# A change to a kernel

A Trainium2 kernel in raw Bass. Each change is traced through the code before it is run; then its result is given, and at the end why.

## The inputs

From the reference program:

~~~python
D_MODEL = 2048
BATCH = 1
SEQ = 256
DEPTH = 1
LRU_WIDTH = D_MODEL
LRU_BLOCKS = 16
LRU_BLOCK_DIM = LRU_WIDTH // LRU_BLOCKS
LRU_C = 8.0
CONV_WIDTH = 4
CONV_LEFT = 2
N_HEADS = 16
N_KV_HEADS = 4
HEAD_DIM = 128
GROUP = N_HEADS // N_KV_HEADS
ATTN_WIDTH = N_HEADS * HEAD_DIM
KV_WIDTH = N_KV_HEADS * HEAD_DIM
WINDOW = 128
BLOCK = 128
ROPE_THETA = 500000.0
ROT_DIM = HEAD_DIM // 4
NORM_EPS = 1e-6
IN_SPLITS = (LRU_WIDTH, LRU_WIDTH, ATTN_WIDTH, KV_WIDTH, KV_WIDTH, ATTN_WIDTH, D_MODEL, D_MODEL)
IN_WIDTH = sum(IN_SPLITS)
DEPTH_2 = 2
MIX_WIDTH = D_MODEL
A_HEAD_DIM = 64
A_WIDTH = 3 * D_MODEL // 8
A_Q_HEADS = A_WIDTH // A_HEAD_DIM
A_KV_HEADS = A_Q_HEADS // 3
A_GROUP = A_Q_HEADS // A_KV_HEADS
A_KV_WIDTH = A_KV_HEADS * A_HEAD_DIM
ATTN_BLOCK = 128
ROT_DIM_2 = A_HEAD_DIM // 4
B_WIDTH = D_MODEL // 4
B_CONV_WIDTH = 31
C_HEAD_DIM = 128
C_HEADS = (MIX_WIDTH - A_WIDTH - B_WIDTH) // C_HEAD_DIM
C_WIDTH = C_HEADS * C_HEAD_DIM
C_CONV_WIDTH = 4
CHUNK = 64
def setup_inputs(seed=0):
    out = dict(first_inputs(seed))
    for name, value in second_inputs(seed + 1).items():
        if name != "x":
            out[name + "_2"] = value
    return out
def setup_inputs(seed=0):
    import zlib
    import numpy as np
    out = dict(_drawn_inputs(seed))
    spreads = {}
    factors = {'lru_b_r': 8.0,
     'lru_b_i': 8.0,
     'attn_sink': 8.0,
     'norm_post_w': 3.465,
     'norm_w_2': 4.269,
     'q_norm_w_2': 8.0,
     'k_norm_w_2': 8.0,
     'sinks_2': 5.041,
     'b_conv_b_2': 7.038,
     'b_ln_w_2': 8.0,
     'b_ln_b_2': 8.0,
     'b_pw_b_2': 8.0,
     'c_onorm_w_2': 7.333}
    for name, (base, spread) in spreads.items():
        noise = np.random.default_rng([zlib.crc32(name.encode()), seed]).standard_normal(out[name].shape)
        drawn = base * np.exp(spread * noise) if base else spread * noise
        out[name] = __import__('jax').numpy.asarray(drawn.astype(out[name].dtype))
    for name, factor in factors.items():
        out[name] = (out[name] * factor).astype(out[name].dtype)
    return out
~~~

## The kernel

This version passes the check below. Parts that the changes do not touch are left out, as marked.

~~~python
import math
from collections import namedtuple
from contextlib import ExitStack, contextmanager
import numpy as np
import concourse.bass as bass
from concourse import mybir
F32 = mybir.dt.float32
F32R = mybir.dt.float32r
I32 = mybir.dt.int32
ACT = mybir.ActivationFunctionType
ALU = mybir.AluOpType
AX_X = mybir.AxisListType.X
P = 128
D = 2048
T = 256
KT = D // P
# ... lines 17 to 29 left out
B_TILES = 4
TAPS_B = 31
C_HEADS, C_DIM, CHUNK = 6, 128, 64
# ... lines 33 to 140 left out
def chain(engine, sem, since=0):
# ... lines 142 to 165 left out
def round_chunk(act, k, s, since, c):
    act.wait_ge(s.xscaled, since.xscaled + c + 1)
    act.activation(k.xn_hi[:, chunk(c)], k.x_whole[:, chunk(c)], ACT.Copy).then_inc(s.chunked, 1)
def split_chunk(dve, k, s, since, c):
    dve.wait_ge(s.chunked, since.chunked + c + 1)
    dve.tensor_tensor(k.xn_lo[:, chunk(c)], k.x_whole[:, chunk(c)], k.xn_hi[:, chunk(c)].bitcast(F32), ALU.subtract).then_inc(s.normed, 1)
# ... lines 172 to 177 left out
class Ring:
    def __init__(self, k, s, first, ready=0, last=None, since=None):
        self.k, self.s, self.first, self.ready, self.last = k, s, first, ready, last
        self.since = since or record(loaded0=0, loaded1=0, rounded=0, split=0, used=0)
# ... lines 182 to 219 left out
    def features(self, pe, n, out, x_hi, x_lo, each=None, whole=True):
        w_hi, w_lo = (w[:, n % SLOTS].rearrange("p (k f) -> p k f", k=KT) for w in (self.k.w_hi, self.k.w_lo))
        if whole:
            self.await_slot(pe, n)
        for kk in range(KT):
            if each is not None:
                each(kk)
            for j, (w, x) in enumerate(((w_hi, x_hi), (w_hi, x_lo), (w_lo, x_hi))):
                ins = pe.matmul(out, w[:, kk], x[:, kk], start=kk == 0 and j == 0, stop=kk == KT - 1 and j == 2)
        ins.then_inc(self.s.used, 1)
# ... lines 230 to 232 left out
        for kk in range(4):
# ... lines 234 to 252 left out
        for kk in range(8):
# ... lines 254 to 282 left out
def first_block(k, t):
    nc = k.nc
    z, aux = k.z, k.aux
    with phase(nc, "b1", B1_SEMS) as s:
        put, goto = k.put, k.goto
        ring = Ring(k, s, 0, 0, SLOTS_1 + SLOTS - 1)
# ... lines 289 to 299 left out
        S = [put(f"S{p}", [P, 2, 2, T]) for p in range(2)]
# ... lines 301 to 345 left out
        def tile(n):
            return z[n][:, 0:T]
# ... lines 348 to 355 left out
        with nc.Block() as block:
# ... lines 357 to 406 left out
            def _(act):
# ... lines 408 to 425 left out
                def round_x(c):
                    for j in range(4 * c, 4 * c + 4):
                        act.wait_ge(s.turned, j + 1)
                        act.activation(k.xn_hi[:, j], aux[j % 4][:, 0:T], ACT.Copy, scale=col(P1_NORM, j)).then_inc(s.xrounded, 1)
# ... lines 430 to 478 left out
                        act.wait_ge(s.conv, 8 * (i - 1) + 4 * b + 4)
                    else:
                        act.wait_ge(s.cleared, 1)
                    act.activation(padded[:, b, 2:2 + T], tile(b), ACT.Copy).then_inc(s.ucopied, 1)
                def round_y(i):
                    act.wait_ge(s.dsteps, 8 * i + 8)
                    act.activation(k.y_hi[:, 2 * i:2 * i + 2], y[:], ACT.Copy).then_inc(s.rounded_y, 1)
                for i in range(LRU_PASSES + 1):
                    n = 4 * i
                    if i:
                        gate_inputs(i - 1)
                        gates(i - 1)
                    ring.round(act, n + 3)
                    if i:
                        tanhs(i - 1)
                    ring.round(act, n + 4)
                    if i < LRU_PASSES:
                        input_copy(i, 0)
                        input_copy(i, 1)
                    if i:
                        exps_lru(i - 1)
                    else:
# ... lines 501 to 512 stand in the diff
                        round_y(i - 1)
                act.wait_ge(s.used, SLOT_K + 4)
                for m in range(2):
                    act.activation(q_tok[:, m], z[m][:, 0:Q], ACT.Copy).then_inc(s.kcopied, 1)
                ring.round(act, SLOT_V + 3)
                ring.round(act, SLOT_V + 4)
                for h in range(2):
                    act.wait_ge(s.kturned, h + 1)
                    act.activation(keys[:, 2 * h:2 * h + 2], both(aux[2 + h]), ACT.Copy).then_inc(s.keyed, 1)
                ring.round(act, SLOT_V + 5)
                ring.round(act, SLOT_V + 6)
                def exps(c, p):
                    act.wait_ge(soft[p], M * c + 5)
                    for h in range(2):
                        for b in range(2):
                            i = 2 * h + b
                            act.activation(S[p][:, h, b], S[p][:, h, b], ACT.Exp, bias=small[p][:, 1, i:i + 1],
                                           accum_out=small[p][:, 3, i:i + 1]).then_inc(exped[p], 1)
                    act.wait_ge(soft[p], M * c + 6)
                    act.activation(small[p][:, 4], small[p][:, 2], ACT.Exp).then_inc(exped[p], 1)
                def copy_weights(c, p):
                    act.wait_ge(flipped[p], c + 1)
# ... lines 535 to 597 left out
                def round_merged(c):
                    for j in range(4 * c, 4 * c + 4):
                        act.wait_ge(s.mturned, j + 1)
                        act.activation(k.xn_hi[:, j], aux[j % 4][:, 0:T], ACT.Copy).then_inc(s.mrounded, 1)
# ... lines 602 to 613 left out
                def squares_out(c):
# ... lines 615 to 617 left out
                    for m in range(2):
                        if c == 3 and m == 0:
                            act.wait_ge(s.out_half, 1)
                        elif c == 3:
# ... lines 622 to 638 left out
            def _(dve):
# ... lines 640 to 656 left out
                def split_x(c):
                    for j in range(4 * c, 4 * c + 4):
                        dve.wait_ge(s.xrounded, j + 1)
                        dve.scalar_tensor_tensor(out=k.xn_lo[:, j], in0=aux[j % 4][:, 0:T], scalar=col(P1_NORM, j),
                                                 in1=k.xn_hi[:, j].bitcast(F32), op0=ALU.mult, op1=ALU.subtract).then_inc(s.xsplit, 1)
# ... lines 662 to 714 left out
                def outputs_lru(i):
                    dve.wait_ge(s.dsteps, 8 * i + 6)
                    dve.tensor_tensor(gate_r[:, :, 0], gate_r[:, :, 0], gate_r[:, :, 1], ALU.add).then_inc(s.dsteps, 1)
                    dve.wait_ge(s.zcopied, 2 * i + 2)
                    dve.wait_ge(s.dsteps, 8 * i + 7)
                    dve.tensor_tensor(y[:], gate_r[:, :, 0], g_all[:], ALU.mult).then_inc(s.dsteps, 1)
                def split_y(i):
                    dve.wait_ge(s.rounded_y, i + 1)
                    dve.tensor_tensor(k.y_lo[:, 2 * i:2 * i + 2], y[:], k.y_hi[:, 2 * i:2 * i + 2].bitcast(F32),
                                      ALU.subtract).then_inc(s.ydone, 1)
                for i in range(LRU_PASSES + 1):
                    n = 4 * i
                    if i:
                        open_gates(i - 1)
                    ring.residual(dve, n + 3)
                    if i == 0:
                        link = chain(dve, s.chain)
                        link(lambda: dve.tensor_scalar(rate[:], params[:, P1_LAM:P1_LAM + 32], -1.0, None, ALU.mult))
                        link(lambda: dve.tensor_tensor(tmp[0][:], rate[:], params[:, P1_LAM:P1_LAM + 32], ALU.min))
                    ring.residual(dve, n + 4)
                    if i < LRU_PASSES:
                        convolve(i, 0)
# ... lines 737 to 743 stand in the diff
                        rlink(lambda: dve.tensor_copy(angle_1[:], pos_1[:]))
                        for m in range(2):
                            rlink(lambda: dve.tensor_tensor(angle_1[:, m], angle_1[:, m], rotary[:], ALU.mult))
# ... lines 747 to 753 stand in the diff
                        split_y(i - 1)
                    else:
                        dve.wait_ge(s.exped, 1)
                        softplus_tail(link, dve, rate[:], tmp[1][:], tmp[0][:], tmp[2][:])
                        link(lambda: dve.tensor_scalar(scale_a[:], rate[:], -8.0, None, ALU.mult))
                        link(lambda: dve.tensor_scalar(scale_t[:], rate[:], 4.0, None, ALU.mult))
                        dve.wait_ge(s.sink_in, 16)
                        for b in range(2):
                            dve.tensor_copy(sinks[:, :, b], sink_row[:]).then_inc(s.sinkready, 1)
                def rotate(m, sem, base):
                    q = q_tok[:, m].rearrange("p (h d) -> p h d", h=4)
                    cos = cos_1[:, m, None, :].to_broadcast([P, 4, ROT_1])
                    a, b = rope_a[:, m], rope_b[:, m]
                    dve.tensor_tensor(a, q[:, :, 0:32], cos, ALU.mult).then_inc(sem, 1)
                    dve.tensor_tensor(b[:, :, 0:16], q[:, :, 16:32], sin_1[:, m, None, 0:16].to_broadcast([P, 4, 16]), ALU.mult)\
                       .then_inc(sem, 1)
                    dve.tensor_tensor(b[:, :, 16:32], q[:, :, 0:16], sin_1[:, m, None, 16:32].to_broadcast([P, 4, 16]), ALU.mult)\
                       .then_inc(sem, 1)
                    dve.wait_ge(sem, base + 3)
                    dve.tensor_tensor(q[:, :, 0:32], a, b, ALU.add).then_inc(sem, 1)
                dve.wait_ge(s.rlooked, 3)
                for m in range(2):
# ... lines 776 to 870 left out
                def split_merged(c):
                    for j in range(4 * c, 4 * c + 4):
                        dve.wait_ge(s.mrounded, j + 1)
                        dve.tensor_tensor(k.xn_lo[:, j], aux[j % 4][:, 0:T], k.xn_hi[:, j].bitcast(F32), ALU.subtract)\
# ... lines 875 to 896 left out
                for c in range(4):
# ... lines 898 to 900 left out
                    elif c == 1:
# ... lines 902 to 916 left out
            def _(pe):
# ... lines 918 to 929 left out
                def first_rows(kk):
                    if kk == 12:
                        pe.wait_ge(s.split, 1)
                    elif kk % 4 == 0:
# ... lines 934 to 948 left out
                def second_rows(kk):
                    if kk == 12:
                        pe.wait_ge(s.split, 2)
                    elif kk % 4 == 0:
                        pe.wait_ge(s.second_split, kk // 4 + 1)
                for i in range(LRU_PASSES):
                    for b in range(2):
                        if i:
                            pe.wait_ge(s.ucopied, 2 * (i - 1) + b + 1)
                            ring.features(pe, 4 * i + b, tile(b), k.xn_hi, k.xn_lo)
                        else:
                            ring.features(pe, b, tile(b), k.xn_hi, k.xn_lo, (first_rows, second_rows)[b], False)
                    for b in range(2):
                        if i:
                            pe.wait_ge(s.zcopied, 2 * (i - 1) + b + 1)
                        ring.features(pe, 4 * i + 2 + b, tile(2 + b), k.xn_hi, k.xn_lo)
                    gates(i)
                pe.wait_ge(s.ucopied, 2 * LRU_PASSES)
                for w in range(4):
                    ring.tokens(pe, SLOT_K + w, w, pair(0), k.xn_hi, k.xn_lo)
# ... lines 969 to 978 left out
                for w in range(4):
                    ring.tokens(pe, SLOT_V + w, w, pair(1), k.xn_hi, k.xn_lo)
# ... lines 981 to 990 left out
                def flip(c, p):
                    pe.wait_ge(soft[p], M * c + 12)
                    for h in range(2):
                        for b in range(2):
                            for kb in range(2):
                                at = kb * T + b * P
                                ins = pe.transpose(aux[2 * p + h][:, at:at + P], S[p][:, h, b, kb * P:kb * P + P], k.ident[:])
                    ins.then_inc(flipped[p], 1)
# ... lines 999 to 1006 left out
                def finish_chunk(c, w):
                    if c < 0:
                        return
                    if w == 0:
                        flip(c, 0)
                    if w == 1:
                        mix(c, 0)
                        flip(c, 1)
                    if w == 2:
                        mix(c, 1)
                for c in range(4):
# ... lines 1018 to 1021 left out
                    for w in range(4):
                        ring.tokens(pe, n + w, w, pair(0), k.xn_hi, k.xn_lo)
                        finish_chunk(c - 1, w)
                    for j in range(4):
# ... lines 1026 to 1029 left out
                        ring.features(pe, n + 4 + j, tile(2 + j % 2), k.xn_hi, k.xn_lo)
# ... lines 1031 to 1042 left out
                for c in range(4):
                    if c == 1:
                        pe.wait_ge(s.silued, 16)
                    elif c:
                        pe.wait_ge(s.mlsig, 2 * (c - 1))
                    for w in range(4):
                        if c == 0 and w == 0:
                            pe.wait_ge(s.qcopied, 8)
                        ring.tokens(pe, SLOT_ML + 4 * c + w, w, pair(c), k.xn_hi, k.xn_lo)
# ... lines 1052 to 1061 left out
                for c in range(4):
# ... lines 1063 to 1066 left out
                    for w in range(4):
                        ring.tokens(pe, SLOT_MA + 4 * c + w, w, pair(c), k.xn_hi, k.xn_lo)
# ... lines 1069 to 1089 left out
                for c in range(4):
# ... lines 1091 to 1094 left out
                    for w in range(4):
                        if c == 0:
                            pe.wait_ge(s.msplit, 4 * w + 4)
                        if c < 3 or w < 3:
                            ring.tokens(pe, SLOT_OUT + 4 * c + w, w, pair(c), k.xn_hi, k.xn_lo)
                        else:
                            ring.last_tokens(pe, SLOTS_1 - 1, pair(3), k.xn_hi, k.xn_lo, s.out_half)
# ... lines 1102 to 1104 left out
LAYER_SEMS = (
# ... lines 1106 to 1114 left out
    "bsummed centred bsquared bsquares bstd bln lsig hid bmixed bsteps byrounded bylo "
    "rows grown prepared masked decays weighted ended gout "
# ... lines 1117 to 1121 left out
LAYER_COUNTS = {
# ... lines 1123 to 1126 left out
    "squared": 6, "fcopied1": 6, "std": 12, "yrounded1": 3, "bsquared": 4, "bstd": 2, "grown": 3, "lsig": 4, "decays": 6,
# ... lines 1128 to 1131 left out
    "centred": 4, "bln": 4, "masked": 12, "hid": 4, "bsteps": 4, "ended": 3, "gout": 6, "kscaled0": 2, "vscaled0": 2,
# ... lines 1133 to 1141 left out
SLOT_C, SLOT_KV, SLOT_Q, SLOT_ZA, SLOT_D, SLOT_ZB, SLOT_ZC, SLOT_OUT2 = 0, 8, 12, 18, 24, 42, 46, 52
# ... lines 1143 to 1149 left out
def delta_places():
    places = {(SLOT_ZC - 1, 6): ("kflip", 0), (SLOT_ZC - 1, 14): ("vflip", 0)}
    for i, step in enumerate(CHAINS):
        places[SLOT_ZC + TICK_K * i // KT, TICK_K * i % KT] = step
    for at, name, c in STATES:
        places[SLOT_ZC + at // KT, at % KT] = (name, c)
    return places
PLACES = delta_places()
# ... lines 1158 to 1160 left out
def layer_parts(k, t, s, layer):
# ... lines 1162 to 1164 left out
    H, G, B = C_HEADS, C_HEADS // 2, B_TILES
    PAD = TAPS_C - 1
    M = 13
    since = record(**{n: layer * count for n, count in LAYER_COUNTS.items()})
    ring = Ring(k, s, SLOTS_1 + layer * SLOTS_2, SLOTS - 1, SLOTS_2 + (SLOTS - 1 if more else 0), since)
# ... lines 1170 to 1175 left out
    cum, sc = put("cum", [P, 2, 2, H]), put("sc", [P, 4, 2, H])
# ... lines 1177 to 1196 left out
    chains = []
    for r in range(2):
        A, AT, X, U, XT = (put(f"{n}{r}", [P, H, CHUNK]) for n in ("A", "AT", "X", "U", "XT"))
        k_beta, v_beta, k_end = (put(f"{n}{r}", [P, H, P]) for n in ("k_beta", "v_beta", "k_end"))
# ... lines 1201 to 1204 left out
        chains.append(record(A=A, AT=AT, X=X, U=U, XT=XT, k_beta=k_beta, v_beta=v_beta, k_end=k_end, solved=solved, w_t=w_t))
# ... lines 1206 to 1217 left out
    S = [put(f"S{p}", [P, 2, 3 * P]) for p in range(2)]
    y_now = [put(f"y_now{p}", [P, T]) for p in range(2)]
    pw = put("pw", [P, B, B * P])
    padded_b = put("padded_b", [P, B, TAPS_B - 1 + T])
# ... lines 1222 to 1224 left out
    before, not_before = put("before", [P, CHUNK]), put("not_before", [P, CHUNK])
# ... lines 1226 to 1228 left out
    acc = put("acc", [P, B, T])
# ... lines 1230 to 1234 left out
    zb = put("zb", [P, B, T])
# ... lines 1236 to 1242 left out
    std, bstd = put("std", [P, 2, T]), put("bstd", [P, T])
    goto(k.feat_at + 12 * 4 * T)
    yb_now = put("yb_now", [P, B, T])
# ... lines 1246 to 1248 left out
    banks = ((aux[2], aux[3]), (aux[0], aux[1]))
    kflipped, kscaled, kended = (s.kflipped0, s.kflipped1), (s.kscaled0, s.kscaled1), (s.kended0, s.kended1)
    kflipped_since, kscaled_since, kended_since = (since.kflipped0, since.kflipped1), (since.kscaled0, since.kscaled1), (since.kended0, since.kended1)
# ... lines 1252 to 1271 left out
    def tile(n):
        return z[n][:, 0:T]
    def bank_of(n):
        return (n + 2) % 3 if n < SLOT_ZC else n % 2
# ... lines 1276 to 1283 left out
    def over(scalars, n, width):
        return scalars[:, :, None].to_broadcast([P, n, width])
    def six(bank):
        return bank[:, 0:H * CHUNK].rearrange("p (h t) -> p h t", h=H)
    def three(bank):
        return bank[:, 0:G * P].rearrange("p (g t) -> p g t", g=G)
# ... lines 1290 to 1318 left out
    def sync(sp):
# ... lines 1320 to 1339 left out
        for n in range(8, SLOTS_2 + 2 * SLOTS):
# ... lines 1341 to 1347 left out
            if n == SLOT_OUT2 + 3:
                sp.wait_ge(s.used, since.used + SLOT_OUT2)
                sp.wait_ge(s.bylo, since.bylo + B)
# ... lines 1351 to 1364 left out
    def scalar(act):
# ... lines 1366 to 1416 left out
        def query_in(j):
# ... lines 1418 to 1421 left out
            elif i == 1:
# ... lines 1423 to 1425 left out
            act.activation(q_raw[i % 2][:, j % 2], tile(bank_of(SLOT_Q + j)), ACT.Copy, scale=col(P2_QN)).then_inc(s.qcopied, 1)
            act.activation(q_sq[:, j % 2], tile(bank_of(SLOT_Q + j)), ACT.Square).then_inc(s.emptied, 1)
# ... lines 1428 to 1434 left out
        def open_a(j):
            act.wait_ge(s.used, since.used + SLOT_ZA + j + 1)
            act.activation(za[:, j], tile(bank_of(SLOT_ZA + j)), ACT.Silu).then_inc(s.emptied, 1)
# ... lines 1438 to 1484 left out
        def head_in(h, i):
# ... lines 1486 to 1493 left out
            act.activation(padded[:, i, PAD:PAD + T], tile(bank_of(n)), ACT.Copy).then_inc(s.copied, 1)
            w = P2_CCONV + 3 * H * (TAPS_C - 1) + 3 * h + i
            act.activation(conv[:, i], tile(bank_of(n)), ACT.Copy, scale=col(w)).then_inc(s.emptied, 1)
# ... lines 1497 to 1525 left out
        def decays(g):
            for n, decay in enumerate((before_decay, until_decay)):
                act.wait_ge(s.masked, since.masked + 4 * g + 2 * n + 2)
                act.activation(decay[:, :, 2 * g:2 * g + 2], decay[:, :, 2 * g:2 * g + 2], ACT.Exp).then_inc(s.decays, 1)
        def branch_squares():
            for b in range(B):
                act.wait_ge(s.centred, since.centred + b + 1)
                act.activation(wide[:, b], acc[:, b], ACT.Square).then_inc(s.bsquared, 1)
        def branch_root():
            act.wait_ge(s.bsquares, since.bsquares + 1)
            act.activation(bstd[:], z[3][:, 0:T], ACT.Ln, bias=k.eps[:], scale=1.0 / (B * P)).then_inc(s.bstd, 1)
            act.wait_ge(s.bstd, since.bstd + 1)
            act.activation(bstd[:], bstd[:], ACT.Exp, scale=-0.5).then_inc(s.bstd, 1)
        def branch_sigmoids():
            for b in range(B):
                act.wait_ge(s.bln, since.bln + b + 1)
                act.activation(wide[:, b], acc[:, b], ACT.Sigmoid, bias=col(P2_LNB + b)).then_inc(s.lsig, 1)
        def branch_round(b):
            act.wait_ge(s.bsteps, since.bsteps + b + 1)
            act.activation(k.y_hi[:, 6 + b], yb_now[:, (b + 2) % B], ACT.Copy).then_inc(s.byrounded, 1)
        for h in range(H):
# ... lines 1547 to 1554 left out
            if n == 27:
                act.wait_ge(s.scalars, since.scalars + 2)
                act.activation(sc[:, 0], cum[:, 0], ACT.Exp).then_inc(s.scexps, 1)
                act.activation(sc[:, 1], sc[:, 3], ACT.Exp).then_inc(s.scexps, 1)
# ... lines 1559 to 1577 left out
        def open_b(j):
# ... lines 1579 to 1581 left out
            act.activation(zb[:, j], tile(bank_of(SLOT_ZB + j)), ACT.Silu).then_inc(s.emptied, 1)
        def open_c(j):
            act.wait_ge(s.used, since.used + SLOT_ZC + j + 1)
            act.activation(zc[:, j], tile(bank_of(SLOT_ZC + j)), ACT.Silu).then_inc(s.emptied, 1)
        def end_keys(r):
            act.wait_ge(s.scalars, since.scalars + 3)
            for h in range(H):
                if h % 3 == 0:
                    act.wait_ge(kscaled[r], kscaled_since[r] + h // 3 + 1)
                bank = banks[r][h // 3]
                act.activation(chains[r].k_end[:, h], bank[:, P * (h % 3):P * (h % 3) + P], ACT.Copy, scale=sc[:, 1, r, h:h + 1])\
                   .then_inc(kended[r], 1)
        def turned_a(r):
            act.wait_ge(aturned[r], aturned_since[r] + 1)
            act.activation(chains[r].AT[:], six(banks[r][0]), ACT.Copy).then_inc(acopied[r], 1)
        def turned_x(r, level):
            act.wait_ge(xturned[r], xturned_since[r] + level - 1)
            act.activation(chains[r].XT[:], six(banks[r][1]), ACT.Copy).then_inc(xtdone[r], 1)
        def keep_solved(r):
            act.wait_ge(uu[r], uu_since[r] + 1)
            for e in range(2):
                act.activation(chains[r].solved[:, e], three(banks[r][e]), ACT.Copy).then_inc(ucopy[r], 1)
# ... lines 1604 to 1609 left out
            act.wait_ge(s.osq, since.osq + G * c + G)
            act.activation(drstd[:, c], dss[:, c], ACT.Ln, bias=k.eps[:], scale=1.0 / C_DIM).then_inc(s.orstd, 1)
            act.wait_ge(s.orstd, since.orstd + 2 * c + 1)
            act.activation(drstd[:, c], drstd[:, c], ACT.Exp, scale=-0.5).then_inc(s.orstd, 1)
        def evacuate(name, r):
            if name == "kflip":
                end_keys(r)
            elif name == "at":
                turned_a(r)
            elif name[:2] == "ux" and name != "ux1":
                turned_x(r, int(name[2]))
            elif name == "uu":
                keep_solved(r)
            elif name == "kv":
                root_outputs(r)
        ring.round(act, SLOT_ZB + 3)
        head_in(H - 1, 2)
        round_a(H - 1)
        silu_qk(H - 1)
        ring.round(act, SLOT_ZB + 4)
        grow(2)
        open_b(0)
        ring.round(act, SLOT_ZB + 5)
# ... lines 1633 to 1643 stand in the diff
                    ring.round(act, n + 3)
                    if n == SLOT_ZC:
                        open_b(3)
                        branch_round(0)
                        branch_round(1)
                    else:
                        open_c(n - SLOT_ZC - 1)
                    if n == SLOT_ZC + 1:
                        branch_round(2)
                        branch_round(3)
                if (n, kk) in PLACES:
                    evacuate(*PLACES[n, kk])
        open_c(H - 1)
        ring.round(act, SLOT_OUT2 + 3)
        ring.round(act, SLOT_OUT2 + 4)
        ring.round(act, SLOT_OUT2 + 5)
        for g in range(G):
            act.wait_ge(s.ygated, since.ygated + g + 1)
            at = 10 + 2 * g
            act.activation(k.y_hi[:, at:at + 2], o_gated[:, g % 2], ACT.Copy).then_inc(s.orounded, 1)
        def square(c):
            for m in range(2):
# ... lines 1666 to 1680 left out
    def vector(dve):
# ... lines 1682 to 1719 left out
        def tap(at):
# ... lines 1721 to 1725 left out
            for b in (first, first + 1):
                w = P2_BCONV + B * n + b
# ... lines 1728 to 1884 left out
        def branch_centre():
            dve.wait_ge(s.bsummed, since.bsummed + 1)
            for b in range(B):
                dve.scalar_tensor_tensor(out=acc[:, b], in0=z[3][:, 0:T], scalar=-1.0 / (B * P), in1=acc[:, b],
                                         op0=ALU.mult, op1=ALU.add).then_inc(s.centred, 1)
        def branch_norm():
            dve.wait_ge(s.bstd, since.bstd + 2)
            for b in range(B):
                dve.scalar_tensor_tensor(out=acc[:, b], in0=acc[:, b], scalar=col(P2_LNW + b), in1=bstd[:],
                                         op0=ALU.mult, op1=ALU.mult).then_inc(s.bln, 1)
        def branch_silu():
            for b in range(B):
# ... lines 1897 to 1899 left out
        def branch_gate(b):
# ... lines 1901 to 1904 left out
            dve.scalar_tensor_tensor(out=yb_now[:, (b + 2) % B], in0=aux[b // 2][:, T * (b % 2):T * (b % 2) + T], scalar=col(P2_PWB + b),
                                     in1=zb[:, b], op0=ALU.add, op1=ALU.mult).then_inc(s.bsteps, 1)
        def mask_rows(g):
            dve.wait_ge(s.prepared, since.prepared + 4)
            dve.wait_ge(s.grown, since.grown + g + 1)
            for decay, sign in ((before_decay, ALU.subtract), (until_decay, ALU.add)):
                for hf in range(2):
# ... lines 1912 to 1914 left out
                    dve.tensor_tensor(out, out, told, sign).then_inc(s.masked, 1)
        def scalars_in():
# ... lines 1917 to 1919 left out
            dve.tensor_tensor(sc[:, 3], cum[:, 1], cum[:, 0], ALU.subtract).then_inc(s.scalars, 1)
        def scalars_out():
            dve.wait_ge(s.scexps, since.scexps + 2)
            dve.wait_ge(s.gexped, since.gexped + 3)
            dve.tensor_tensor(sc[:, 2], sc[:, 0], beta[:], ALU.mult).then_inc(s.scalars, 1)
# ... lines 1925 to 1946 left out
            if h == 1:
                scalars_out()
            ring.residual(dve, n + 4)
            if h == 0:
                taps(4)
            convolve(h, 1)
            if n + 2 == 35:
                branch_norm()
            if h + 1 < H:
                soften(h + 1)
            ring.residual(dve, n + 5)
            if h == 0:
                taps(4)
            if h == 1:
                taps(3)
            if n + 2 == 38:
                branch_silu()
        norm(H - 2)
        open_heads(H - 1)
        ring.residual(dve, SLOT_ZB + 3)
        convolve(H - 1, 2)
        ring.residual(dve, SLOT_ZB + 4)
# ... lines 1969 to 1974 stand in the diff
            dve.wait_ge(s.ended, since.ended + g + 1)
            for i in range(2):
                q = qk[:, 2 * (2 * g + i)].rearrange("p (r t) -> p r t", r=2)
                there = grown[g][:].rearrange("p (r h) t -> p r h t", r=2)[:, :, i]
                dve.wait_ge(s.norm, since.norm + 2 * (2 * g + i) + 1)
# ... lines 1980 to 1994 stand in the diff
                scalars = over(beta[:, r, 3 * b:3 * b + 3], 3, P)
                dve.tensor_tensor(chains[r].v_beta[:, 3 * b:3 * b + 3], three(banks[r][b]), scalars, ALU.mult).then_inc(vscaled[r], 1)
        def decay_keys(r):
            ch = chains[r]
            dve.wait_ge(kk_done[r], kk_done_since[r] + 1)
            dve.wait_ge(s.weighted, since.weighted + 6)
            dve.tensor_tensor(ch.A[:], six(banks[r][0]), before_decay[:, r], ALU.mult).then_inc(amat[r], 1)
        def decay_queries(r):
            ch = chains[r]
            dve.wait_ge(qk_done[r], qk_done_since[r] + 1)
            dve.wait_ge(s.decays, since.decays + 6)
            dve.tensor_tensor(until_decay[:, r], six(banks[r][1]), until_decay[:, r], ALU.mult).then_inc(intra[r], 1)
            dve.wait_ge(amat[r], amat_since[r] + 1)
            dve.tensor_tensor(ch.X[:], ch.A[:], masks(levels[:, 0]), ALU.mult).then_inc(xdone[r], 1)
            dve.wait_ge(xdone[r], xdone_since[r] + 1)
            dve.tensor_tensor(ch.X[:], ch.X[:], masks(ident_c), ALU.add).then_inc(xdone[r], 1)
        def open_turned(r):
            ch = chains[r]
            dve.wait_ge(acopied[r], acopied_since[r] + 1)
            dve.tensor_tensor(ch.XT[:], ch.AT[:], masks(level_t), ALU.mult).then_inc(xtdone[r], 1)
            dve.wait_ge(xtdone[r], xtdone_since[r] + 1)
            dve.tensor_tensor(ch.XT[:], ch.XT[:], masks(ident_c), ALU.add).then_inc(xtdone[r], 1)
        def mask_product(r, level):
            dve.wait_ge(ux[r], ux_since[r] + level)
            dve.tensor_tensor(chains[r].U[:], six(banks[r][0]), masks(levels[:, level]), ALU.mult).then_inc(ucopied[r], 1)
        def add_product(r, level):
            ch = chains[r]
            dve.wait_ge(xx[r], xx_since[r] + level)
            if level < 5:
                dve.wait_ge(xdone[r], xdone_since[r] + level + 1)
                dve.tensor_tensor(ch.X[:], six(banks[r][0]), ch.X[:], ALU.add).then_inc(xdone[r], 1)
            else:
                dve.wait_ge(xtdone[r], xtdone_since[r] + 6)
                dve.tensor_tensor(ch.XT[:], six(banks[r][0]), ch.XT[:], ALU.add).then_inc(xtdone[r], 1)
        def keep_w(r):
            dve.wait_ge(ww[r], ww_since[r] + 1)
            for hf in range(2):
                dve.tensor_copy(chains[r].w_t[:, hf], six(banks[r][hf])).then_inc(wt[r], 1)
        def new_values(c):
            dve.wait_ge(s.ws, since.ws + c)
            dve.wait_ge(ucopy[c // 2], ucopy_since[c // 2] + 2)
            dve.tensor_tensor(vnew[:], chains[c // 2].solved[:, c % 2], three(aux[3]), ALU.subtract).then_inc(s.vnew, 1)
        def new_state(c):
            if c < 3:
                dve.wait_ge(s.kv, since.kv + c + 1)
            if c == 0:
                for o in range(2):
                    dve.tensor_copy(state[0][:, o::2], three(z[2 + o])).then_inc(s.sstate, 1)
            elif c < 3:
# ... lines 2044 to 2052 left out
            dve.tensor_copy(o_sb[c % 2][:], three(aux[2])).then_inc(s.ocopied, 1)
        def norm_outputs(c):
            dve.wait_ge(s.orstd, since.orstd + 2 * c + 2)
            dve.tensor_tensor(o_sb[c % 2][:], o_sb[c % 2][:], over(drstd[:, c], G, P), ALU.mult).then_inc(s.on, 1)
        def weigh_outputs(c):
            dve.wait_ge(s.oturned, since.oturned + c + 1)
            for o in range(2):
                dve.tensor_scalar(o_all[:, o::2, CHUNK * c:CHUNK * c + CHUNK], three(aux[0])[:, :, part_of(half_of(o, c))],
                                  col(P2_ONORM), None, ALU.mult).then_inc(s.osteps, 1)
        def evacuate(name, r):
            if name == "kflip":
                scale_keys(r)
            elif name == "vflip":
                scale_values(r)
            elif name == "kk":
                decay_keys(r)
            elif name == "qk":
                decay_queries(r)
            elif name == "at":
                open_turned(r)
            elif name[:2] == "ux":
                mask_product(r, int(name[2]))
            elif name[:2] == "xx":
                add_product(r, int(name[2]))
            elif name == "ww":
                keep_w(r)
                if r == 1:
                    norm_outputs(0)
            elif name == "ws":
                new_values(r)
                if r >= 2:
                    norm_outputs(r - 1)
            elif name == "kv":
                new_state(r)
            elif name == "tail":
                weigh_outputs(r)
        dve.wait_ge(s.levels_in, since.levels_in + 64)
        for kk in range(KT):
            if (SLOT_ZC - 1, kk) in PLACES:
                evacuate(*PLACES[SLOT_ZC - 1, kk])
        for n in range(SLOT_ZC, SLOT_OUT2):
            for kk in range(KT):
                if kk in (5, 7, 9, 11):
                    ring.residual_part(dve, n + 3, (kk - 5) // 2)
                if kk == 1 and n == SLOT_ZC:
                    grow_queries(1)
                    branch_gate(3)
                if kk == 1 and n == SLOT_ZC + 1:
                    grow_queries(2)
                if (n, kk) in PLACES:
                    evacuate(*PLACES[n, kk])
        ring.residual(dve, SLOT_OUT2 + 3)
        norm_outputs(3)
        ring.residual(dve, SLOT_OUT2 + 4)
        weigh_outputs(3)
        dve.wait_ge(s.emptied, since.emptied + 44)
        dve.wait_ge(s.osteps, since.osteps + 8)
        for g in range(G):
            if g == 2:
                dve.wait_ge(s.olo, since.olo + 1)
            dve.tensor_tensor(o_gated[:, g % 2], o_all[:, 2 * g:2 * g + 2], zc[:, 2 * g:2 * g + 2], ALU.mult).then_inc(s.ygated, 1)
            if g:
                at = 10 + 2 * g - 2
                dve.wait_ge(s.orounded, since.orounded + g)
                dve.tensor_tensor(k.y_lo[:, at:at + 2], o_gated[:, (g - 1) % 2], k.y_hi[:, at:at + 2].bitcast(F32), ALU.subtract)\
                   .then_inc(s.olo, 1)
# ... lines 2119 to 2121 left out
        def add(c):
            if c < 3:
                dve.wait_ge(s.used, since.used + SLOT_OUT2 + OUT_LAST[c] + 1)
            for m in range(2):
                if c == 3 and m == 0:
                    dve.wait_ge(s.out_half, since.out_half + 1)
                elif c == 3:
# ... lines 2129 to 2141 left out
    def tensor(pe):
# ... lines 2143 to 2164 left out
        for j in range(B):
            if j >= 2:
                pe.wait_ge(s.opened, since.opened + j - 1)
            ring.features(pe, 2 * j, tile(2 - 2 * (j % 2)), k.raw_hi, k.raw_lo, None if j else first_rows)
            ring.features(pe, 2 * j + 1, tile(3 - 2 * (j % 2)), k.raw_hi, k.raw_lo)
# ... lines 2170 to 2173 left out
        for b in range(2):
            ring.features(pe, SLOT_KV + b, tile(2 + b), k.xn_hi, k.xn_lo, None if b else normed_rows)
        pe.wait_ge(s.opened, since.opened + 4)
        ring.halves(pe, SLOT_KV + 2, 0, (tile(0), tile(1)), k.xn_hi, k.xn_lo)
# ... lines 2178 to 2182 left out
        ring.halves(pe, SLOT_KV + 3, 1, (tile(0), tile(1)), k.xn_hi, k.xn_lo)
        def turn_queries(i):
            pe.wait_ge(s.qcopied, since.qcopied + 2 * i + 2)
            pe.wait_ge(s.emptied, since.emptied + 4 + 2 * i + 2)
            if i:
                pe.wait_ge(s.roped, since.roped + 4 * i)
            else:
                pe.wait_ge(s.kroped, since.kroped + 4)
            pe.matmul(aux[0][:, 0:2 * T], turn[:], q_raw[i % 2][:], start=True, stop=True).then_inc(s.qturned, 1)
            pe.matmul(aux[1][:, 0:2 * T], k.blocks[:], q_sq[:], start=True, stop=True).then_inc(s.qturned, 1)
        def narrow():
            pe.wait_ge(s.split12, since.split12 + 1)
            for kk in range(KT):
                for i, (w, x) in enumerate(((w12_hi, k.xn_hi), (w12_hi, k.xn_lo), (w12_lo, k.xn_hi))):
# ... lines 2197 to 2213 left out
        def scores(u):
# ... lines 2215 to 2218 left out
            elif p == 0:
# ... lines 2220 to 2229 left out
        def flip(u):
            p, c = u % 2, u // 2
            pe.wait_ge(soft[p], soft_since[p] + M * c + M)
            for h in range(2):
                pe.transpose(aux[2 * p + h][:, 0:P], S[p][:, h, 0:P], k.ident[:])
                pe.transpose(aux[2 * p + h][:, P:2 * P], S[p][:, h, P:2 * P], k.ident[:])
                ins = pe.transpose(aux[2 * p + h][:, 2 * P:3 * P], S[p][:, h, 2 * P:3 * P], k.ident[:])
            ins.then_inc(flipped[p], 1)
# ... lines 2238 to 2242 left out
                here = slice(64 * h, 64 * h + 64)
                pe.matmul(aux[2 * p][here, 0:T], values[:, 0, at:at + 64], S[p][:, h, 0:T], start=True, stop=False)
                ins = pe.matmul(aux[2 * p][here, P:T], values[:, 1, at:at + 64], S[p][:, h, T:3 * P], start=False, stop=True)
            ins.then_inc(mixed[p], 1)
        def sum_squares(h):
            pe.wait_ge(s.squared, since.squared + h + 1)
            pe.matmul(z[3][:, 0:2 * T], k.ones[:], sq[:], start=True, stop=True).then_inc(s.summed, 1)
        def branch_sum(what):
            for b in range(B):
                ins = pe.matmul(z[3][:, 0:T], k.ones[:], what[:, b], start=b == 0, stop=b == B - 1)
            return ins
        def branch_product():
            pe.wait_ge(s.levels_in, since.levels_in + 64)
            pe.wait_ge(s.hid, since.hid + B)
            pe.wait_ge(yout[0], yout_since[0] + 3)
            for m in range(B):
                for b in range(B):
                    ins = pe.matmul(aux[m // 2][:, T * (m % 2):T * (m % 2) + T], pw[:, b, P * m:P * m + P], wide[:, b],
                                    start=b == 0, stop=b == B - 1)
                ins.then_inc(s.bmixed, 1)
        def rows_of(g):
            for u in range(4):
# ... lines 2265 to 2295 stand in the diff
                pe.wait_ge(s.taps, since.taps + 2 * 2 * TAPS_B)
                pe.wait_ge(s.std, since.std + 2)
                branch_sum(acc).then_inc(s.bsummed, 1)
            if n == 33:
                pe.wait_ge(s.bsquared, since.bsquared + B)
                pe.wait_ge(s.std, since.std + 4)
                branch_sum(wide).then_inc(s.bsquares, 1)
            if n in (36, 39):
                pe.wait_ge(s.std, since.std + 2 * ((n - 30) // 3) + 2)
                rows_of((n - 36) // 3)
        def keys_by_token(r):
            pe.wait_ge(s.norm, since.norm + 2 * H)
            if r == 0:
                pe.wait_ge(yout[1], yout_since[1] + 3)
            else:
                pe.wait_ge(s.bsteps, since.bsteps + B)
            for h in range(H):
                ins = pe.transpose(part4(banks[r][h // 3], h % 3), qk[:, 2 * h + 1, P * r:P * r + P], k.ident[:])
            ins.then_inc(kflipped[r], 1)
        def values_by_token(r):
            pe.wait_ge(kended[r], kended_since[r] + H)
            pe.wait_ge(s.silued, since.silued + silus_before(H))
            for h in range(H):
                ins = pe.transpose(part4(banks[r][h // 3], h % 3), v_all[:, h, P * r:P * r + P], k.ident[:])
# ... lines 2320 to 2322 left out
        def key_products(r):
            pe.wait_ge(vscaled[r], vscaled_since[r] + 2)
            for h, hf in halves_of_heads():
                keyed = qk[:, 2 * h + 1, at_half(r, hf)]
                ins = pe.matmul(block(banks[r][0], h, hf), keyed, keyed, start=True, stop=True)
            ins.then_inc(kk_done[r], 1)
        def query_products(r):
            for h, hf in halves_of_heads():
                ins = pe.matmul(block(banks[r][1], h, hf), qk[:, 2 * h + 1, at_half(r, hf)], qk[:, 2 * h, at_half(r, hf)],
# ... lines 2332 to 2341 left out
        def turn_a(r):
            pe.wait_ge(amat[r], amat_since[r] + 1)
            turn_blocks(banks[r][0], chains[r].A).then_inc(aturned[r], 1)
        def product_of_a(r, level):
            ch = chains[r]
# ... lines 2347 to 2349 left out
            by_block(banks[r][0], ch.AT, ch.X).then_inc(ux[r], 1)
            if level == 2:
                pe.wait_ge(intra[r], intra_since[r] + 1)
            elif level > 2:
                pe.wait_ge(xtdone[r], xtdone_since[r] + level)
            if level > 1:
                turn_blocks(banks[r][1], ch.X).then_inc(xturned[r], 1)
        def product_of_x(r, level):
            ch = chains[r]
# ... lines 2359 to 2361 left out
            by_block(banks[r][0], left, right).then_inc(xx[r], 1)
        def solve_values(r):
            ch = chains[r]
            pe.wait_ge(xtdone[r], xtdone_since[r] + 7)
            for h, hf in halves_of_heads():
                here = part_of(hf)
                out = part4(banks[r][half_of(h, hf)], h // 2)[here]
                ins = pe.matmul(out, ch.XT[here, h], ch.v_beta[here, h], start=True, stop=True)
            ins.then_inc(uu[r], 1)
        def solve_keys(r):
            ch = chains[r]
            pe.wait_ge(ucopy[r], ucopy_since[r] + 2)
            for h, hf in halves_of_heads():
                here = part_of(hf)
                ins = pe.matmul(banks[r][hf][:, CHUNK * h:CHUNK * h + CHUNK], ch.k_beta[here, h], ch.XT[here, h], start=True, stop=True)
            ins.then_inc(ww[r], 1)
        def from_state(c):
# ... lines 2379 to 2382 left out
            for h, g, here in pairs_of(c):
                ins = pe.matmul(part4(aux[3], g)[here], chains[r].w_t[:, half_of(h, c), h], state[(c - 1) % 2][:, h], start=True, stop=True)
            ins.then_inc(s.ws, 1)
        def to_state(c):
            r = c // 2
            ch = chains[r]
# ... lines 2389 to 2421 left out
        def step(name, r):
            if name == "kflip":
                keys_by_token(r)
            elif name == "vflip":
                values_by_token(r)
            elif name == "kk":
                key_products(r)
            elif name == "qk":
                query_products(r)
            elif name == "at":
                turn_a(r)
            elif name[:2] == "ux":
                product_of_a(r, int(name[2]))
            elif name[:2] == "xx":
                product_of_x(r, int(name[2]))
            elif name == "uu":
                solve_values(r)
            elif name == "ww":
                solve_keys(r)
            elif name == "ws":
                from_state(r)
            elif name == "kv":
                to_state(r)
            elif name == "tail":
                turn_outputs(r)
        for n in range(SLOT_ZB, SLOT_OUT2):
            def between(kk):
                if (n, kk) in PLACES:
                    step(*PLACES[n, kk])
            pe.wait_ge(s.emptied, since.emptied + (n - 10 if n <= SLOT_ZC else n - 9))
            ring.features(pe, n, tile(bank_of(n)), k.xn_hi, k.xn_lo, between)
# ... lines 2453 to 2456 left out
            if n == SLOT_ZB + 1:
                pe.wait_ge(s.masked, since.masked + 12)
                sum_squares(H - 1)
# ... lines 2460 to 2468 left out
        for i, (c, w) in enumerate(OUT_ORDER):
            if w == 0:
                if c == 0:
                    pe.wait_ge(s.sstate, since.sstate + states(2))
                elif c == 1:
# ... lines 2474 to 2476 left out
            if c == 0 and w:
                if w == 1:
                    pe.wait_ge(s.bylo, since.bylo + B)
# ... lines 2480 to 2489 left out
    def gpsimd(pool):
# ... lines 2491 to 2498 left out
        for r in range(2):
            here = over(cum[:, 0, r], H, CHUNK)
# ... lines 2501 to 2507 left out
        def branch_split(b):
            pool.wait_ge(s.byrounded, since.byrounded + b + 1)
            pool.tensor_tensor(k.y_lo[:, 6 + b], yb_now[:, (b + 2) % B], k.y_hi[:, 6 + b].bitcast(F32), ALU.subtract).then_inc(s.bylo, 1)
        for u in range(4):
            split_a(u)
        for g in range(G):
# ... lines 2514 to 2516 left out
            for r in range(2):
                there = before_decay[:, r, 2 * g:2 * g + 2]
                pool.tensor_tensor(there, there, over(beta[:, r, 2 * g:2 * g + 2], 2, CHUNK), ALU.mult).then_inc(s.weighted, 1)
        for b in range(B):
# ... lines 2521 to 2553 left out
def build(nc, t):
    with ExitStack() as stack:
# ... lines 2556 to 2575 left out
        k.xn_hi, k.xn_lo = (put(n, [P, KT, T], F32R) for n in ("xn_hi", "xn_lo"))
# ... lines 2577 to 2585 left out
        k.aux = [stack.enter_context(nc.psum_tensor(f"aux{n}", [P, 2 * T], F32)) for n in range(4)]
# ... lines 2587 to 2658 left out
~~~

## The check

Each version is built for the chip and then run in the instruction-level simulator with its race detector on. The run must end, and the outputs must be finite and agree with the reference within bounds. A version can fail by a data race, a semaphore race, a deadlock, NaN or inf, wrong values, a read of memory that it has not written, or a refusal by the build. The simulator fills memory that was never written with NaN and refuses most reads of bytes that still belong to an earlier tile.

## Change 1, to the kernel above

~~~diff
--- before.py
+++ after.py
@@ -501,12 +501,12 @@
                         act.wait_ge(s.chain, 2)
                         act.activation(tmp[1][:], tmp[0][:], ACT.Exp).then_inc(s.exped, 1)
                     ring.round(act, n + 5)
-                    if i == 0:
+                    if i == 2:
                         act.wait_ge(s.rchain, RCHAIN_1 + 8)
                         act.activation(sin_1[:, :, 0:16], rest_1[:, :, 0:16], ACT.Sin, scale=-1.0).then_inc(s.rlooked, 1)
                         act.activation(sin_1[:, :, 16:32], rest_1[:, :, 16:32], ACT.Sin).then_inc(s.rlooked, 1)
                     ring.round(act, n + 6)
-                    if i == 0:
+                    if i == 2:
                         act.wait_ge(s.rchain, RCHAIN_1 + 16)
                         act.activation(cos_1[:], rest_1[:], ACT.Sin).then_inc(s.rlooked, 1)
                     if i:
@@ -737,7 +737,7 @@
                         convolve(i, 1)
                     if i:
                         scan(i - 1)
-                    else:
+                    if i == 2:
                         rlink = chain(dve, s.rchain)
                         dve.wait_ge(s.counted, 1)
                         dve.wait_ge(s.rotary_in, 16)
@@ -747,7 +747,7 @@
                     ring.residual(dve, n + 5)
                     if i:
                         outputs_lru(i - 1)
-                    else:
+                    if i == 2:
                         reduce_angles(rlink, dve, angle_1[:], turns_1[:], rest_1[:], (s.rlooked, 2))
                     ring.residual(dve, n + 6)
                     if i:
@@ -1633,11 +1633,9 @@
         decays(2)
         root_qk(H - 1)
         open_b(1)
+        end_keys(0)
         ring.round(act, SLOT_ZB + 6)
         open_b(2)
-        for kk in range(KT):
-            if (SLOT_ZC - 1, kk) in PLACES:
-                evacuate(*PLACES[SLOT_ZC - 1, kk])
         for n in range(SLOT_ZC, SLOT_OUT2):
             for kk in range(KT):
                 if kk == 3:
@@ -1969,6 +1967,12 @@
         mask_rows(2)
         ring.residual(dve, SLOT_ZB + 5)
         branch_gate(0)
+        def scale_keys(r):
+            dve.wait_ge(s.scalars, since.scalars + 3)
+            dve.wait_ge(kflipped[r], kflipped_since[r] + 1)
+            for b in range(2):
+                scalars = over(sc[:, 2, r, 3 * b:3 * b + 3], 3, P)
+                dve.tensor_tensor(chains[r].k_beta[:, 3 * b:3 * b + 3], three(banks[r][b]), scalars, ALU.mult).then_inc(kscaled[r], 1)
         def grow_queries(g):
             dve.wait_ge(s.grown, since.grown + g + 1)
             dve.tensor_copy(ends[:, g], grown[g][:, :, CHUNK - 1::CHUNK]).then_inc(s.ended, 1)
@@ -1980,15 +1984,10 @@
                 dve.tensor_tensor(there, q, there, ALU.mult).then_inc(s.gout, 1)
         grow_queries(0)
         norm(H - 1)
+        scale_keys(0)
         ring.residual(dve, SLOT_ZB + 6)
         branch_gate(1)
         branch_gate(2)
-        def scale_keys(r):
-            dve.wait_ge(s.scalars, since.scalars + 3)
-            dve.wait_ge(kflipped[r], kflipped_since[r] + 1)
-            for b in range(2):
-                scalars = over(sc[:, 2, r, 3 * b:3 * b + 3], 3, P)
-                dve.tensor_tensor(chains[r].k_beta[:, 3 * b:3 * b + 3], three(banks[r][b]), scalars, ALU.mult).then_inc(kscaled[r], 1)
         def scale_values(r):
             dve.wait_ge(vflipped[r], vflipped_since[r] + 1)
             for b in range(2):
@@ -2265,31 +2264,36 @@
                 rate = decay_rate[:, u // 2, 2 * g + u % 2:2 * g + u % 2 + 1]
                 ins = pe.matmul(part4(z[3], u), rate.to_broadcast([P, P]), cumulate[:], start=True, stop=True)
             ins.then_inc(s.rows, 1)
+        def squares_of(h):
+            if h == 0:
+                pe.wait_ge(s.scalars, since.scalars + 1)
+            elif h == 1:
+                pe.wait_ge(s.centred, since.centred + B)
+            elif h == 2:
+                pe.wait_ge(s.bstd, since.bstd + 1)
+            else:
+                pe.wait_ge(s.masked, since.masked + 4 * (h - 3) + 4)
+            sum_squares(h)
         for n in range(SLOT_Q, SLOT_ZB):
+            def within(kk):
+                if kk == 6 and n in (15, 17, 19):
+                    turn_queries((n - 15) // 2)
+                if kk == 4 and n == 26:
+                    flip(0)
+                if kk == 6 and n >= 29 and n % 3 == 2:
+                    squares_of((n - 29) // 3)
             pe.wait_ge(s.emptied, since.emptied + n - 10)
-            ring.features(pe, n, tile(bank_of(n)), k.xn_hi, k.xn_lo)
-            if n in (14, 16, 18):
-                turn_queries((n - 14) // 2)
+            ring.features(pe, n, tile(bank_of(n)), k.xn_hi, k.xn_lo, within)
             if n == 20:
                 narrow()
             if n == 21:
                 turn_narrow()
             if n == 23:
                 cumulated()
-            if n >= 25 and n % 3 == 1:
+            if n >= 28 and n % 3 == 1:
                 flip((n - 25) // 3)
             if n >= 22 and n % 3 == 1 and n < 40:
                 scores((n - 22) // 3)
-            if n >= 28 and n % 3 == 1:
-                if n == 28:
-                    pe.wait_ge(s.scalars, since.scalars + 1)
-                elif n == 31:
-                    pe.wait_ge(s.centred, since.centred + B)
-                elif n == 34:
-                    pe.wait_ge(s.bstd, since.bstd + 1)
-                elif n >= 37:
-                    pe.wait_ge(s.masked, since.masked + 4 * ((n - 37) // 3) + 4)
-                sum_squares((n - 28) // 3)
             if n >= 26 and n % 3 == 2:
                 mix((n - 26) // 3)
             if n == 30:
~~~

### Trace

1. The diff in order.
 - ACT in `first_block`: the two `Sin` groups writing `sin_1` and `cos_1`, with `rchain` waits and `rlooked` increments, move from `i == 0` to `i == 2`.
 - DVE in `first_block`: the `rlink` chain on `angle_1` and its `reduce_angles` move from pass 0 to pass 2.
 - ACT in `layer_parts`: `end_keys(0)` goes before `ring.round(act, SLOT_ZB + 6)`, and the walk over `PLACES` at `SLOT_ZC - 1` is deleted.
 - DVE in `layer_parts`: the definition of `scale_keys` moves up, and a direct call `scale_keys(0)` is added before `ring.residual(dve, SLOT_ZB + 6)`. It touches `aux[2]`, `aux[3]`, `chains[0].k_beta` and `kscaled[0]`.
 - PE: `turn_queries`, `flip(0)` and `sum_squares(0..4)` move inside the next slot's `features` through `within`.

2. Rotary move: can ACT and DVE block each other at `i == 2`? With n = 8, DVE runs `scan(1)`, the `rlink` chain, `residual(13)`, `outputs_lru(1)`, `reduce_angles`, `residual(14)`. ACT runs `exps_lru(1)`, `round(13)`, the wait for `RCHAIN_1 + 8`, two `Sin`, `round(14)`, the wait for `RCHAIN_1 + 16`, the last `Sin`, `round_y(1)`. `residual(13)` needs only `round(13)`. `outputs_lru(1)` waits for `zcopied` 4, which DVE's own `open_gates(1)` gives at the head of the same pass. `reduce_angles` waits for `rlooked` 2, given before `round(14)`. No cycle. The consumer waits `dve.wait_ge(s.rlooked, 3)` after the loop. The placement of `rest_1` and `angle_1` is left out, so an overlap with pass buffers cannot be judged.

3. `turn_queries` within slots 15, 17, 19. It writes `aux[0]` and `aux[1]`, while slot 15 accumulates in `z[(15+2)%3]` = `z[2]`. The Trainium skill (PSUM page) says `first_mm` clears bits only in the bank it writes, so the open group survives. Slot 15 starts on `emptied` 5, slot 17 on 7 and slot 19 on 9; these are slots 12, 14 and 16. `turn_queries(1)` needs `qcopied` 4 and `emptied` 8, given after slot 15, which ended before slot 17. If `query_in(2)` waits for the turn in slot 15, that turn needs slots 12 and 13 and `kroped` 4. Closed by the starting waits.

4. `flip(0)` now runs at kk 4 of slot 26, after `scores(1)`. It writes `aux[0]` and `aux[1]`; `scores(1)` belongs to p = 1, whose banks by the same pattern are `aux[2]` and `aux[3]`. `flip(0)` waits for `soft[0]` at M, and `mix(0)` still comes after slot 26. Some waits of `scores` are left out; no printed line ties them to `flip(0)`.

5. `squares_of`: slots 29, 32, 35, 38, 41 give h = 0..4. `z[3]` is outside the range of `(n + 2) % 3`. From slot 29 to slot 41 the writers of `z[3]` are in order sum 0 (29), branch sum (30), sum 1 (32), branch squares (33), sum 2 (35), rows 0 (36), sum 3 (38), rows 1 (39), sum 4 (41). That is the former order. The waits are preserved: `scalars` 1, `centred` 4, `bstd` 1, `masked` 4 and 8. Slot 32 starts on `emptied` 22, which is slot 29, free of sum 1. The rows call at n = 36 waits for `std` 6, from the sum in slot 35. Closed.

6. Early `scale_keys(0)` and `end_keys(0)`: is there a cycle? PE does `kflip` at slot 45, kk 6, because `PLACES` holds `(SLOT_ZC - 1, 6): ("kflip", 0)`. Slot 45 needs round and residual 45, both earlier than the new calls, and `emptied` 35, which is `open_b(0)`, also earlier. `keys_by_token(0)` waits for `norm` 12, from `norm(H - 1)` just before the new call. ACT waits for `kscaled` 1 and 2 from DVE. No cycle. The removed ACT walk would have done only `kflip`, since `vflip` has no ACT branch; one `end_keys(0)` remains.

7. Is the DVE call likewise single? The DVE text after its `evacuate` definition is outside every hunk and still reads:
 `dve.wait_ge(s.levels_in, since.levels_in + 64)`
 `for kk in range(KT): if (SLOT_ZC - 1, kk) in PLACES: evacuate(*PLACES[SLOT_ZC - 1, kk])`
 At kk = 6 this is `evacuate("kflip", 0)`, and its first branch calls `scale_keys(r)`. `delta_places` is not altered. So `scale_keys(0)` is issued twice on DVE: once before `residual(48)`, once after `branch_gate(2)`. `kscaled[0]` receives 4 increments per layer, against `"kscaled0": 2` in `LAYER_COUNTS`.

8. What orders the second call? It waits for `scalars` 3 and `kflipped[0]` 1, both already met, and reads `three(banks[0][b])`, that is `aux[2]` and `aux[3]`. On PE, `values_by_token(0)` at slot 45, kk 14 writes those same banks with `pe.transpose(part4(banks[r][h // 3], h % 3), v_all...)`. Its waits are `kended[0]` 6 and `silued`. `kended[0]` comes from `end_keys(0)`, which needs `kscaled[0]` 1 and 2, both supplied by the first call. Thus PE may write the value transposes without waiting for the second DVE read.

9. Does the reverse order hold, with DVE behind the transposes? Before the second call DVE passes `residual(48)`, `branch_gate(1)`, `branch_gate(2)` and the wait for `levels_in`. `residual(48)` follows `round(48)`, which follows `end_keys(0)` on ACT: this places DVE after the release of PE, not after `vflipped[0]`. The printed wait for `vflipped[0]` is in `scale_values`, after the second `scale_keys`. Some lines of `branch_gate` are left out, but its operands are `zb`, `aux[0]`, `aux[1]`, `yb_now` and a column of `params`, and none of these is made by `vflip`. So PE writes and DVE reads of `aux[2]` and `aux[3]` are unordered. The PSUM page warns that two engines on one bank and quadrant must be kept apart by a semaphore.

10. Further consequences. If the transposes land first, the second call rewrites `k_beta` with scaled values instead of scaled keys, and `solve_keys(0)` uses it: wrong numbers. In the second layer the ACT wait for `kscaled[0]` at 2 + 1 and 2 + 2 is already met by the 4 increments of the first layer, so `end_keys(0)` may read banks before `kflip`. Both come after the first overlap of step 8. No wait is starved, so no hang follows.

11. Weighing: the moves of steps 2 to 6 show no printed fault. The duplicate `scale_keys(0)` is certain, and its first effect is an unordered DVE read of `aux[2]`/`aux[3]` against PE's value transposes in the first layer run. The race detector is expected to report this before any output is compared; wrong values rank second.

Verdict before the run: it fails with a data race (chance of passing: 4 in 100).

### Result

The version failed with a data race.

~~~text
PsumBankConflict: PSUM bank conflict (core 0): DVE READ(aux2) and the earlier PE WRITE(aux2) both use PSUM bank 6, partitions 0-31, and nothing orders them: the earlier instruction is PE instruction #7529 and engine DVE is only synchronized with PE instructions through #7502.
Prior Instruction I-15261 :  PE Matmult out=[dt.float32@aux2_set+256:[[512, 128], [1, 128]]] in=[dt.float32@ident_55_set:[[128, 128], [1, 128]], dt.float32@v_all_0_8407_set+512:[[1536, 128], [1, 128]]] start_tensor_calc=True stop_tensor_calc=True is_transpose=True tile_size=(128, 128) tile_position=(0, 0) 
Current Instruction I-11241 : DVE TensorTensor wait:S[layer_kflipped0]>=1 out=[dt.float32@k_beta0_0_8368_set:[[768, 128], [1, 384]]] in=[dt.float32@aux2_set:[[512, 128], [1, 384]], dt.float32@sc_0_8334_set+24:[[48, 128], [1, 3], [0, 128]]] op=AluOpType.mult  update:S[layer_kscaled0]++1
~~~

## Trying a fix

Steps 7 to 9 found this: I-11241, the second `scale_keys(0)` on DVE, reads `aux2`; I-15261, a PE transpose of `v_all`, writes it as #7529, while DVE is synchronized through #7502. The walk must issue only `scale_values(0)`, keeping the early call.

~~~diff
--- before.py
+++ after.py
@@ -2087,7 +2087,5 @@
                 weigh_outputs(r)
         dve.wait_ge(s.levels_in, since.levels_in + 64)
-        for kk in range(KT):
-            if (SLOT_ZC - 1, kk) in PLACES:
-                evacuate(*PLACES[SLOT_ZC - 1, kk])
+        scale_values(0)
         for n in range(SLOT_ZC, SLOT_OUT2):
             for kk in range(KT):
~~~

One call of `scale_keys(0)` remains, ahead of `kended[0]` and hence of the value transposes; `scale_values(0)` still waits for `vflipped[0]`. `kscaled[0]` again rises by 2 per layer, matching `LAYER_COUNTS`. The walk held only `kflip` and `vflip`, so no step is lost. The remaining risk is a later fault that the stop in slot 45 hid, such as a left-out overlap of buffers or a count in the second layer; no printed line points to one. Chance of passing: 90 in 100.

The patched version passed the check.

The run confirms that the early `scale_keys(0)` and `end_keys(0)` stand in the simulator once the second call is gone; the patched version was not run on a chip. The patch cures the fault and gives up no part of the change. That the walk "held only `kflip` and `vflip`" leans on the left-out `STATES` lines. The moves of the change were not tested one by one.

## Why change 1 failed

The deciding rule is that PE and DVE accesses to one bank and quadrant need an ordering; it stands in the Trainium skill's PSUM page. Before the change, `kscaled[0]` reached 2 only after DVE's last key read. A chip would be harmed if the two accesses met in time, and even without overlap `k_beta` could be rebuilt from values (not run).

The trace in hindsight. Steps 7, 8 and 9 decided it, and they hold. Step 9's remark that `residual(48)` does not cover `vflip` rested partly on left-out ring lines; the message settles it. Steps 2 and 4 also leaned on left-out lines (placement of `rest_1`, waits of `scores`); the patched version keeps both moves and passed, which settles them for the simulator only. Step 10's second-layer fault is absent from the patched version, where `kscaled[0]` receives 2 per layer; its effect alone was not run.

To carry over. When a call is hoisted out of a table-driven loop on several engines, check on each engine that the loop no longer reaches it. Then recount the semaphore that the call increments against its per-layer constant and against the wait that frees the bank.
